# A change to a kernel

A Trainium2 kernel in raw Bass. Each change is traced through the code before it is run; then its result is given, and at the end why.

## The inputs

From the reference program:

~~~python
D_MODEL = 1024
BATCH = 1
SEQ = 256
DEPTH = 2
CONV_CH = D_MODEL // 4
CONV_WIDTH = 31
MOBA_HEADS = 4
MOBA_HEAD_DIM = D_MODEL // 16
MOBA_WIDTH = MOBA_HEADS * MOBA_HEAD_DIM
MOBA_BLOCK = 256
MOBA_TOPK = 3
MOBA_Q_CHUNK = 64
GLA_HEADS = 4
GLA_WIDTH = D_MODEL // 2
GLA_DV = GLA_WIDTH // GLA_HEADS
GLA_DK = GLA_DV // 2
GLA_GATE_RANK = 16
GLA_TAU = 16.0
GLA_CHUNK = 32
MIX_WIDTH = CONV_CH + MOBA_WIDTH + GLA_WIDTH
D_FF = 2816
FFN_CONV_WIDTH = 3
NORM_EPS = 1e-6
NEG_INF = -1e30
COL_A = 2 * CONV_CH
COL_B = 3 * MOBA_WIDTH
COL_C_Q = GLA_HEADS * GLA_DK
COL_C_K = GLA_HEADS * GLA_DK
COL_C_V = GLA_WIDTH
COL_C_G = GLA_GATE_RANK
COL_C_R = GLA_WIDTH
COL_C = COL_C_Q + COL_C_K + COL_C_V + COL_C_G + COL_C_R
IN_COLS = COL_A + COL_B + COL_C
CTX_LEN = 256
GRID_W = 64
HEAD_DIM = 64
N_HEADS = D_MODEL // HEAD_DIM
NA_HEADS = N_HEADS // 2
WA_HEADS = N_HEADS - NA_HEADS
WA_KV_HEADS = max(1, WA_HEADS // 4)
NA_KH = 8
NA_KW = 16
WA_WINDOW = 128
WA_BLOCK = 128
N_MOD = 9
def setup_inputs(seed=0):
    out = dict(first_inputs(seed))
    for name, value in second_inputs(seed + 1).items():
        if name != "x":
            out[name + "_2"] = value
    return out
def setup_inputs(seed=0):
    import zlib
    import numpy as np
    out = dict(_drawn_inputs(seed))
    spreads = {}
    factors = {'conv_b': 2.856,
     'conv_ln_b': 5.712,
     'ffn_conv_b': 2.914,
     'b_ada_2': 2.778,
     'norm_g_2': 8.0,
     'qk_norm_g_2': 8.0,
     'na_rpb_2': 8.0,
     'wa_sink_2': 8.0}
    for name, (base, spread) in spreads.items():
        noise = np.random.default_rng([zlib.crc32(name.encode()), seed]).standard_normal(out[name].shape)
        drawn = base * np.exp(spread * noise) if base else spread * noise
        out[name] = __import__('jax').numpy.asarray(drawn.astype(out[name].dtype))
    for name, factor in factors.items():
        out[name] = (out[name] * factor).astype(out[name].dtype)
    return out
~~~

## The kernel

This version passes the check below. Parts that the changes do not touch are left out, as marked.

~~~python
from contextlib import ExitStack
import numpy as np
import concourse.bass as bass
from concourse import mybir
F32 = mybir.dt.float32
F32R = mybir.dt.float32r
BF16 = mybir.dt.bfloat16
I32 = mybir.dt.int32
ALU = mybir.AluOpType
ACT = mybir.ActivationFunctionType
AX = mybir.AxisListType
P = 128
D = 1024
KT = D // P
SEQ = 256
CTX = 256
DEPTH = 2
FF = 2816
FT = FF // P
PAIRS = FT // 2
TAPS = 31
HALO = TAPS - 1
CHUNK = 32
# ... lines 24 to 29 left out
ADA_RING = 2
GROUPS = ((0, 6), (6, 11))
# ... lines 32 to 72 left out
    def __init__(self, kind, n_units, u, l=0, blk=0, m0=0, pairs=0, ffn=0):
        self.kind, self.n_units, self.u = kind, n_units, u
        self.l, self.blk, self.m0, self.pairs, self.ffn = l, blk, m0, pairs, ffn
def make_plan():
    blocks = []
    total = dict(u=0)
    def add(kind, units, **kw):
        blocks.append(Block(kind, units, total["u"], **kw))
        total["u"] += units
    def ffn(l, blk, groups, which=0):
# ... lines 83 to 97 left out
def first_unit(kind, l, blk=0):
# ... lines 99 to 102 left out
def down_unit(l, blk, ffn, half, j):
    b = next(b for b in PLAN if b.kind == "down" and (b.l, b.blk, b.ffn) == (l, blk, ffn)
             and b.m0 <= j < b.m0 + b.pairs)
    return b.u + half * b.pairs + j - b.m0
# ... lines 107 to 117 stand in the diff
        if blk == 1 and kind == "ffn":
            self.early = 2 * l
        self.tok = count["tok"]
        self.v = count["v"]
        self.upd = count["upd"]
        self.sq = count["sq"]
        self.rs = count["rs"]
        self.sc = count["sc"]
        self.hr = count["hr"]
        self.pair = count["pair"]
        self.grp = count["grp"]
# ... lines 129 to 136 stand in the diff
MIX1_OUT = [1, G, 3, G, 5, G, 7, G, G, 0, 2, 4, 6]
# ... lines 138 to 143 stand in the diff
def make_streams():
# ... lines 145 to 155 stand in the diff
        for name, n in more.items():
            c[name] += n
        return st
    def norm(s, solo, blk, which, l, old):
        add(s, "norm", [G, G, G, G], solo, dict(tok=1, upd=1 if old else 0, sq=3, rs=1, sc=8, hr=8, nm=1), l=l,
            blk=blk, which=which, old=old)
    def ffn(s, solo, l, blk, which):
        steps = []
        for a, b in GROUPS:
            steps += [up_unit(l, blk, which, m, q) for m in range(a, b)
# ... lines 166 to 171 stand in the diff
        u0 = first_unit("in1", l)
        o0 = first_unit("out", l, 1)
        steps = [G if u is G else u0 + u for u in MIX1_UNITS]
        steps += [G] * 6
        steps += [G if u is G else o0 + u for u in MIX1_OUT]
        tok = count["A"]["tok"] + 8
        add("A", "mix1", steps, True, dict(tok=9, sq=3, rs=3, hr=4, grp=4), l=l)
        return Old("A", 2, tok, None)
    def in2(s, l, solo, kv_only, late=False):
# ... lines 181 to 183 left out
        if kv_only:
            steps = ka + [va[0], G, va[1], G, va[2], va[3]] + [kv[0], kv[1], G, G]
        else:
            steps = qa + [ka[0], G, ka[1], G, ka[2], ka[3]] + [va[0], G, va[1], G, va[2], va[3]] + kv
            steps += [qb[0], G, qb[1], G, qb[2], qb[3]] + ([] if late else [G, G])
        n = 2 if kv_only else 4
        return add(s, "in2", steps, solo, dict(tok=5 if kv_only else 9 - late, qk=n, rs=n), l=l, kv_only=kv_only,
                   late=late)
    def att2(s, l, solo, proj):
        add(s, "att2", [G] * (19 if solo else 3 * 18), solo, dict(tok=16 + proj.late, grp=16), l=l, proj=proj)
# ... lines 194 to 200 stand in the diff
        norm("A", True, 1, 1, l, mix1(l))
        old = ffn("A", True, l, 1, 0)
    add("A", "final", [G, G, G], True, dict(tok=1, upd=1, sq=3, rs=1, nm=1), blk=1, old=old)
    for s in "AB":
        old = None
        for l in range(DEPTH):
            last = l == DEPTH - 1
            if s == "B" and last:
                norm(s, False, 2, 0, l, old)
                old = ffn(s, False, l, 2, 0)
# ... lines 211 to 214 left out
            old = ffn(s, False, l, 2, 0)
            norm(s, False, 2, 1, l, old)
            att2(s, l, last, in2(s, l, False, False, last))
            old = out2(s, l, last)
# ... lines 219 to 225 left out
    def __init__(self, s, stage, i, unit):
        self.s, self.stage, self.i, self.unit = s, stage, i, unit
        self.g, self.final, self.ada = None, False, 0
# ... lines 229 to 239 left out
def make_order():
    todo = {s: weave([Visit(s, st, i, u) for st in STAGES[s] for i, u in enumerate(st.steps)]) for s in "AB"}
    joint = next(i for i, v in enumerate(todo["A"]) if not v.stage.solo)
    shared = {v.unit for v in todo["B"] if v.unit is not None}
# ... lines 244 to 286 left out
    at = {}
    for v in order:
# ... lines 289 to 294 left out
        v.final = v.s == "B" or v.unit not in shared
    assert sorted(units) == list(range(TOTAL["u"]))
    return order, units
ORDER, UNITS = make_order()
# ... lines 299 to 304 stand in the diff
            continue
        left = len(st.steps) - v.i
        if st.kind == "mix1":
            v.ada = int(left in (3, 4))
# ... lines 309 to 316 stand in the diff
    assert t == ADA_UNITS, t
place_ada()
def visits_until():
    n = dict(A=0, B=0)
# ... lines 321 to 328 left out
class Group:
    def __init__(self, i, tok, q, keys, v, scale=1.0, causal=None, bias=None, window=None, sink=None, si=0, yi=0,
                 out=None, dst=None):
        self.i, self.tok, self.q, self.keys, self.v, self.scale = i, tok, q, keys, v, scale
        self.causal, self.bias, self.window = causal, bias, window
        self.sink, self.si, self.yi, self.out, self.dst = sink, si, yi, out, dst
        self.nk = SEQ * len(keys)
class Counter:
    def __init__(self):
        self.steps = 0
        self.mm = None
# ... lines 340 to 398 left out
    def __init__(self, new, s):
        self.done = new("done" + s)
        self.evac = new("evac" + s)
        self.upd = new("upd" + s)
        self.fin = new("fin" + s)
        self.squared = new("squared" + s)
        self.summed = new("summed" + s)
        self.stats = new("stats" + s)
        self.var = new("var" + s)
        self.r0 = new("r0" + s)
        self.rstd = new("rstd" + s)
        self.spread = new("spread" + s)
        self.scaled = new("scaled" + s)
        self.h_hi = new("h_hi" + s)
        self.h_ready = new("h_ready" + s)
        self.biased = new("biased" + s)
        self.conv1 = new("conv1" + s)
        self.conv2 = new("conv2" + s)
        self.silued = new("silued" + s)
        self.hid_f32 = new("hid_f32" + s)
        self.hid_hi = new("hid_hi" + s)
        self.hid_ready = new("hid_ready" + s)
        self.qk_sq = new("qk_sq" + s)
        self.vt_in = new("vt_in" + s)
        self.vt_out = new("vt_out" + s)
        self.roped = new("roped" + s)
        self.scores = new("scores" + s)
        self.negmax = new("negmax" + s)
        self.sink_exp = new("sink_exp" + s)
        self.probs_exp = new("probs_exp" + s)
        self.probs = new("probs" + s)
        self.probsT = new("probsT" + s)
        self.probsT_sb = new("probsT_sb" + s)
        self.pv = new("pv" + s)
        self.y_hi = new("y_hi" + s)
class Stream:
    def __init__(self, name, half):
        self.name, self.half = name, half
# ... lines 437 to 439 left out
def build_kernel(nc, xT, ctxT, wstream, adastream, par, const, imask, cond, outT):
    with ExitStack() as ctx:
        K = 1024
        whole = (nc.sbuf_base + 31) // 32 * 32
        base = (whole + 127) // 128 * 128
        SPACE = 207 * K
        ctx.enter_context(nc.sbuf_tensor("whole", [P, SPACE // 4], F32))
        def at(name, off, shape, dt=F32, limit=SPACE):
            size = int(np.prod(shape[1:])) * (2 if dt == BF16 else 4)
            assert off + size <= limit - (base - whole), (name, off, size)
            return nc.alloc_sbuf_tensor_at(name, shape, dt, offset=base + off)
# ... lines 451 to 461 left out
        PAR = sb("PAR", [P, N_PAR])
# ... lines 463 to 466 left out
        GATE = sb("GATE", [P, DEPTH, 3, KT, 2])
        EXPO = sb("EXPO", [P, 16])
        NS = sb("NS", [P, DEPTH, 8])
        S = Semaphores(lambda name: ctx.enter_context(nc.semaphore(name)))
# ... lines 471 to 485 stand in the diff
            s.SQ2 = at("SQ2" + n, arena + 18 * K, [P, 2, 4, SEQ])
            s.VT = at("VT" + n, arena + 4 * K, [P, SEQ])
# ... lines 488 to 496 left out
        A.SQ = [at("SQA0", AA + 30 * K, [P, 4, SEQ]), at("SQA1", AA + 34 * K, [P, 4, SEQ])]
        B.SQ = [at("SQB0", AB + 20 * K, [P, 4, SEQ]), at("SQB1", AB, [P, 4, SEQ])]
# ... lines 499 to 504 stand in the diff
        A.PTS = at("PTSA", AA + 26 * K, [P, 2, 2, 512])
        B.PR = at("PRB", AB + 18 * K, [P, 2, 2, SEQ])
        B.PTS = at("PTSB", AB + 22 * K, [P, 2, 2, SEQ])
        ROT = at("ROT", AA + 34 * K, [P, 4, SEQ])
# ... lines 509 to 516 left out
        QKG = at("QKG", AA + 16 * K, [P, 4, SEQ])
        KD = at("KD", AA + 20 * K, [P, 2, SEQ])
# ... lines 519 to 525 left out
        ST = at("ST", AA + 30 * K, [P, NCH, 2, P])
# ... lines 527 to 530 left out
        HC = at("HC", AA + 46 * K, [P, 2, HALO + SEQ])
        SQ_LN = at("SQ_LN", AA + 46 * K, [P, 2, SEQ])
        AC = at("AC", AA + 49 * K, [P, 2, SEQ])
# ... lines 534 to 544 stand in the diff
            return glue(g.tok) if st.kind == "mix1" else ps(st, g.tok)
        def group_evac(s, st):
            return S.glue if st.kind == "mix1" else s.sem.evac
        def blocks(st, tok):
            return ps(st, tok)[:, :, :].rearrange("p a (b n) -> p (a b) n", n=SEQ)
        def glue_blocks(n):
            return glue(n)[:, :, :].rearrange("p a (b n) -> p (a b) n", n=SEQ)
        def con(name, n):
            o = _par["c_" + name]
            return CON[:, o:o + n]
        def par1(name, i=0, rows=slice(0, P)):
# ... lines 556 to 564 left out
        def wait(eng, sem, value):
            if isinstance(value, int) and value <= 0:
                return
            eng.wait_ge(sem, value)
        def up_token(st, i, m):
            first = st.tok + (i and GROUPS[0][1] - GROUPS[0][0] + 2)
            return first + m - (st.early is not None and i == 0 and m == 0)
        def norm_token(st):
            return st.tok + (st.early is not None and st.which == 1)
# ... lines 574 to 659 left out
        def _(pool):
# ... lines 661 to 680 left out
            def final(s, st):
# ... lines 682 to 685 left out
            def mix1(s, st):
# ... lines 687 to 697 left out
            def ffn(s, st):
                for i in range(len(st.steps)):
# ... lines 700 to 706 stand in the diff
            def in2(s, st):
                parts = qk_parts(s, st)
# ... lines 709 to 715 left out
            def att2(s, st):
                for k in range(len(st.steps)):
                    if st.proj.late and k == 1:
                        root(s, st.proj.rs + 3, 16)
                    yield
# ... lines 721 to 727 stand in the diff
            at_step = {}
            for v in ORDER:
# ... lines 730 to 733 left out
        def _(pe):
            now = Counter()
            def open_token(s, st, tok):
                n = st.ring
                need = tok - n + 1
                if st.fresh and tok < st.tok + n:
                    need = max(need, st.tok)
                    if s is A and st.solo and st.blk == 2:
                        pe.wait_ge(B.sem.evac, COUNT["B"]["tok"])
                if s is B and tok < n:
                    pe.wait_ge(A.sem.evac, STAGES["A"][FIRST_JOINT].tok)
# ... lines 745 to 747 left out
            def weights():
                g = now.visit.g
                pe.wait_ge(S.w_lo, g + 1)
                return W_lo[:, g % RAW, :], W_hi[:, g % HIGH, :]
            def three(out, wl, wh, xl, xh, start, stop):
                pe.matmul(out, wl, xh, start=start, stop=False, skip_group_check=True)
                pe.matmul(out, wh, xl, start=False, stop=False, skip_group_check=True)
                return pe.matmul(out, wh, xh, start=False, stop=stop, skip_group_check=True)
            def plain(s, st, b, q, hw):
                wl, wh = weights()
                for t in range(2):
                    for k in range(4):
                        kt = 4 * (q % 2) + k
                        if t == 0 and q < 2:
                            pe.wait_ge(s.sem.h_ready, hw(kt))
                        c = slice(256 * k + P * t, 256 * k + P * t + P)
                        mm = three(b[:, 2 * (q // 2) + t, :], wl[:, c], wh[:, c], s.H_lo[:, kt, :], s.H_hi[:, kt, :],
                                   kt == 0 and t == 0, kt == 7)
                mm.then_inc(s.sem.done, 1)
# ... lines 767 to 789 left out
            def token(s, st, tok, q):
                wl, wh = weights()
                o = 256 * (q // 2)
                for tt in range(2):
                    out = ps(st, tok)[:, tt, o:o + 256]
                    tk = slice(P * tt, P * tt + P)
                    for k in range(4):
                        kt = 4 * (q % 2) + k
                        c = slice(256 * k, 256 * k + 256)
                        pe.matmul(out, s.H_lo[:, kt, tk], wh[:, c], start=q == 0 and k == 0, stop=False,
                                  skip_group_check=True)
                        pe.matmul(out, s.H_hi[:, kt, tk], wl[:, c], start=False, stop=False, skip_group_check=True)
                        mm = pe.matmul(out, s.H_hi[:, kt, tk], wh[:, c], start=False, stop=kt == KT - 1,
                                       skip_group_check=True)
                mm.then_inc(s.sem.done, 1)
            def stats(s, p, cols, rhs, width):
                for c, tiles in enumerate(cols):
                    for i, b in enumerate(tiles):
                        mm = pe.matmul(p[:, 0, width * c:width * c + width], b, rhs, start=c == 0 and i == 0,
                                       stop=i == len(tiles) - 1, skip_group_check=True)
                mm.then_inc(s.sem.stats, 1)
            def spread(s, rs, outs):
                pe.wait_ge(s.sem.rstd, rs + 1)
                for out, src, rep in outs:
                    if rep == P:
                        mm = pe.transpose(out, src.to_broadcast([P, P]), ident)
                    for h in range(2 if rep == 64 else 0):
                        mm = pe.matmul(out[64 * h:64 * h + 64], src[:, h:h + 1].to_broadcast([P, 64]), ident,
# ... lines 818 to 823 stand in the diff
                    pe.wait_ge(s.sem.summed, 3 * st.nm + i + 1)
                    for tt in range(2):
                        mm = pe.matmul(p[:, 0, tt:tt + 1], s.SQ[kt // 4][:, kt % 4, P * tt:P * tt + P],
                                       con("ones", 1), start=i == 0 and tt == 0, stop=i == 2, skip_group_check=True)
                mm.then_inc(s.sem.stats, 1)
# ... lines 829 to 831 left out
            def norm(s, st):
# ... lines 833 to 847 left out
            def ffn(s, st):
                tok, pair = st.tok, st.pair
                first = True
                for a, b in GROUPS:
                    for m in range(a, b):
# ... lines 853 to 864 left out
                        first = False
                        tok += 1
                    for half in range(2):
                        open_token(s, st, tok)
                        out = blocks(st, tok)
                        for j in range(a, b):
                            wl, wh = weights()
                            pe.wait_ge(s.sem.hid_ready, pair + j + 1)
                            for k in range(2):
                                for t in range(4):
                                    c = slice(512 * k + P * t, 512 * k + P * t + P)
                                    x = slice(SEQ * k, SEQ * k + SEQ)
                                    mm = three(out[:, t, :], wl[:, c], wh[:, c], s.HID[:, j - a, 1, x],
                                               s.HID[:, j - a, 0, x], j == a and k == 0 and t % 2 == 0,
                                               j == b - 1 and k == 1)
# ... lines 880 to 885 stand in the diff
                    if q in (0, 4):
                        open_token(s, st, tok + q // 4)
                    feat(s, st, tok + q // 4, q % 4, h_need)
                    yield
            def scores(s, st, g):
# ... lines 891 to 895 left out
                for n, k in enumerate(g.keys):
                    for h in range(2):
                        b = slice(64 * h, 64 * h + 64)
                        mm = pe.matmul(p[:, h, SEQ * n:SEQ * n + SEQ], g.q[b], k[b], start=True, stop=True,
                                       skip_group_check=True)
# ... lines 901 to 1176 left out
                def at(k, what):
                    if 0 <= k < n:
                        if s is A and what is scores and k == 8:
                            pe.wait_ge(s.sem.roped, st.l + 1)
                            pe.wait_ge(B.sem.evac, KV_READY[st.l])
                        what(s, st, gs[k])
# ... lines 1183 to 1207 left out
            def out2(s, st):
                pe.wait_ge(s.sem.evac, st.tok)
# ... lines 1210 to 1216 stand in the diff
            for n, v in enumerate(ORDER):
                now.visit = v
# ... lines 1219 to 1225 left out
        def _(act):
            def split(g):
# ... lines 1228 to 1233 left out
                act.activation(W_hi[:, g % HIGH, :], W_raw[:, g % RAW, :], ACT.Copy).then_inc(S.w_hi, 1)
            def evacuated(s, tok):
                wait(act, s.sem.evac, tok)
            def squares(s, st):
                if st.old is None and s is A and st.blk == 1:
                    act.wait_ge(S.x_in, 32)
                    for i in range(2):
                        if i == 0:
                            act.activation(s.SQ[0][:, :, :], s.X[:, 0:4, :], ACT.Square).then_inc(s.sem.squared, 1)
                        else:
                            act.activation(s.SQ[1][:, 0:2, :], s.X[:, 4:6, :], ACT.Square).then_inc(s.sem.squared, 1)
                            act.activation(s.SQ[1][:, 2:4, :], s.X[:, 6:8, :], ACT.Square).then_inc(s.sem.squared, 1)
                    return
                if st.old is None:
                    if s is A:
# ... lines 1249 to 1254 stand in the diff
                if st.old is not None:
                    act.wait_ge(s.sem.upd, st.upd + 1)
                act.activation(s.SQ[1][:, 0:2, :], s.X[:, 4:6, :], ACT.Square).then_inc(s.sem.squared, 1)
                if st.old is not None:
                    act.wait_ge(s.sem.evac, st.old.tok + 1)
                act.activation(s.SQ[1][:, 2:4, :], s.X[:, 6:8, :], ACT.Square).then_inc(s.sem.squared, 1)
# ... lines 1261 to 1264 left out
            def early_squares(s, st):
                act.wait_ge(s.sem.evac, st.old.tok)
                early_half(s, st, 0, 4)
                act.activation(s.SQ[0][:, :, :], s.X[:, 0:4, :], ACT.Square).then_inc(s.sem.squared, 1)
# ... lines 1269 to 1298 left out
            def ffn(s, st):
                for i, (a, b) in enumerate(GROUPS):
                    v = st.v + (i and 6 * (GROUPS[0][1] - GROUPS[0][0]))
                    for n in range(6 * (b - a)):
                        m, j = n // 4 - 1, n % 4
                        if 0 <= m < b - a:
                            p = blocks(st, up_token(st, i, m))
                            pair = st.pair + a + m
                            if j == 0:
# ... lines 1308 to 1320 left out
                                else:
                                    wait(act, s.sem.hid_f32, pair)
                                    act.activation(s.SG[:, :].rearrange("p (a b) -> p a b", a=2), p[:, 0:2, :],
                                                   ACT.Silu).then_inc(s.sem.silued, 1)
                            if j == 1 and st.blk == 1:
                                act.wait_ge(s.sem.conv2, 2 * pair + 1)
                                act.activation(s.SG[:, :], flat(U[:, 0:2, :]), ACT.Silu).then_inc(s.sem.silued, 1)
                            if j == 2:
# ... lines 1329 to 1334 stand in the diff
                b = g.i % 2
                p, pr = group_ps(st, g), buffers(s, st)[0]
# ... lines 1337 to 1516 left out
                def at(k, what, *more):
                    if 0 <= k < n:
                        what(s, st, gs[k], *more)
# ... lines 1520 to 1541 left out
                        at(k - 1, y_part)
                        at(k, exp_half, 1)
                    yield
# ... lines 1545 to 1551 stand in the diff
                if 1 <= n <= AHEAD:
                    split(n - 1)
                if n == FIRST_STEPS:
# ... lines 1555 to 1561 left out
                if not conditioned and v.stage.kind == "mix1":
                    act.wait_ge(S.cond_in, 16)
                    act.activation(SC[:, :, :], SC[:, :, :], ACT.Silu).then_inc(S.cond_ready, 1)
                    conditioned = True
        @block.vector
        def _(dve):
            count = Counter()
# ... lines 1569 to 1607 left out
            def variance(s, rs, src, n, size, eps):
                dve.wait_ge(s.sem.stats, rs + 1)
                dve.tensor_scalar(s.V_[:, 0:n], src, 1.0 / size, eps, ALU.mult, ALU.add).then_inc(s.sem.var, 1)
            def refine(s, rs, n):
# ... lines 1612 to 1614 left out
                dve.scalar_tensor_tensor(s.RS[:, 0:n], s.T_[:, 0:n], 1.5, s.R0[:, 0:n], ALU.add, ALU.mult)\
                   .then_inc(s.sem.rstd, 1)
            def release(sem, value, evac, tok):
# ... lines 1618 to 1647 stand in the diff
                step(dve.tensor_tensor(a[:, 0:2, :], a[:, 0:2, :], a[:, 2:4, :], ALU.add))
                dve.tensor_tensor(a[:, 0, :], a[:, 0, :], a[:, 1, :], ALU.add).then_inc(s.sem.summed, 1)
                for i in range(2):
# ... lines 1651 to 1653 left out
            def early_low(s, st, a, b):
                for kt in range(a, b):
                    dve.wait_ge(S.h0_hi, KT * st.early + kt + 1)
# ... lines 1657 to 1659 left out
            def rooted(s, st, b):
                dve.wait_ge(s.sem.done, st.v + 4)
                dve.wait_ge(S.root_out, st.early + 1)
                dve.tensor_tensor(b[:, :, :], b[:, :, :], bcast_mid(ROOT[:, :], 4), ALU.mult).then_inc(S.rooted, 1)
            def norm(s, st):
# ... lines 1665 to 1725 left out
            def ffn(s, st):
                gate = None if st.blk == 1 else (st.l, 2 * st.ffn)
                for i, (a, b) in enumerate(GROUPS):
                    first = st.tok + (i and GROUPS[0][1] - GROUPS[0][0] + 2)
                    v = st.v + (i and 6 * (GROUPS[0][1] - GROUPS[0][0]))
                    for n in range(6 * (b - a)):
# ... lines 1732 to 1736 left out
                        if 0 <= m < b - a:
# ... lines 1738 to 1742 left out
                            if j == 0 and st.blk == 1:
# ... lines 1744 to 1759 left out
                                if a + m == 0:
                                    release(S.root_out, st.early + 1, s.sem.evac, tok + 1)
                            if j == 1:
                                dve.wait_ge(s.sem.silued, pair + 1)
                                out = s.HF[:, m, 1, :]
                                if st.blk == 1:
                                    dve.tensor_tensor(out, s.SG[:, :], flat(U[:, 2:4, :]), ALU.mult)\
                                       .then_inc(s.sem.hid_f32, 1)
                                else:
                                    dve.tensor_tensor(out.rearrange("p (a b) -> p a b", a=2),
                                                      s.SG[:, :].rearrange("p (a b) -> p a b", a=2), p[:, 2:4, :],
                                                      ALU.mult).then_inc(s.sem.hid_f32, 1)
                                    release(s.sem.hid_f32, pair + 1, s.sem.evac, tok)
                            if j == 2:
                                dve.wait_ge(s.sem.hid_hi, pair + 1)
# ... lines 1775 to 1780 stand in the diff
                p = group_ps(st, g)
                x = p[:, :, 0:SEQ]
# ... lines 1783 to 1792 left out
                if g.sink is None and g.scale == 1.0:
                    dve.tensor_reduce(s.NM[:, b, :], sc, AX.X, ALU.max, negate=True).then_inc(s.sem.negmax, 1)
# ... lines 1795 to 2148 left out
                def at(k, what):
                    if 0 <= k < n:
                        what(s, st, gs[k])
# ... lines 2152 to 2185 left out
            def out2(s, st):
                for n in range(8):
                    if n == 7:
                        update(s, st, (st.l, 1), st.tok, 0, st.v + 6)
                    yield
# ... lines 2191 to 2197 stand in the diff
            for n, v in enumerate(ORDER):
                if 2 <= n < 2 + AHEAD:
# ... lines 2200 to 2242 left out
    for half in range(2):
# ... lines 2244 to 2272 left out
        for half in range(2):
# ... lines 2274 to 2278 left out
    at = [0]
# ... lines 2280 to 2287 left out
    for st in PLAN:
# ... lines 2289 to 2342 left out
~~~

## The check

Each version is built for the chip and then run in the instruction-level simulator with its race detector on. The run must end, and the outputs must be finite and agree with the reference within bounds. A version can fail by a data race, a semaphore race, a deadlock, NaN or inf, wrong values, a read of memory that it has not written, or a refusal by the build. The simulator fills memory that was never written with NaN and refuses most reads of bytes that still belong to an earlier tile.

## Change 1, to the kernel above

~~~diff
--- before.py
+++ after.py
@@ -107,11 +107,12 @@
 QB_ORDER = np.concatenate([np.arange(64) + 64 * h for t in range(4) for h in (t, t + 4)])
 class Stage:
     def __init__(self, s, kind, steps, count, solo, ring, fresh, l=0, blk=0, which=0, ffn=0, old=None, kv_only=False,
-                 late=False, proj=None):
+                 late=False, proj=None, side=0, mate=None):
         self.s, self.kind, self.steps = s, kind, steps
         self.solo, self.ring, self.fresh = solo, ring, fresh
         self.l, self.blk, self.which, self.ffn, self.old, self.kv_only = l, blk, which, ffn, old, kv_only
-        self.late, self.proj = late, proj
+        self.late, self.proj, self.side, self.mate = late, proj, side, mate
+        self.place = None
         self.early = None
         if (blk == 1 and kind == "norm" or kind == "mix1") and l + which > 0:
             self.early = 2 * l + which - 1
@@ -129,8 +130,8 @@
         self.qk = count["qk"]
         self.nm = count["nm"]
 class Old:
-    def __init__(self, s, ring, tok, gate):
-        self.s, self.ring, self.tok, self.gate = s, ring, tok, gate
+    def __init__(self, s, ring, tok, gate, side=0, place=None, both=None):
+        self.s, self.ring, self.tok, self.gate, self.side, self.place, self.both = s, ring, tok, gate, side, place, both
 G = None
 MIX1_UNITS = [0, 2, 1, 3, 10, 11, 12, G, 13, 14, 15, 16, 17, 18, G, 4, 5, G, 6, 7, 8, G, 9, G, 19, G, 20, G, 21, G, 22]
 OUT_UNITS = [0, 2, 4, 6, 1, 3, 5, 7]
@@ -138,6 +139,8 @@
 GLUE = 13
 LATE_BIAS = 6
 FIRST_KV = 17
+LEAD = 3
+TAIL = GROUPS[-1][1] - GROUPS[-1][0]
 B_FIRST = {24: 21, 25: 23}
 A_FIRST = {24: 3, 25: 5}
 COPY_FIRST = (4, 10, 16, 18, 23)
@@ -145,11 +148,14 @@
     count = {s: dict(tok=0, v=0, upd=0, sq=0, rs=0, sc=0, hr=0, pair=0, grp=0, qk=0, nm=0) for s in "AB"}
     stages = dict(A=[], B=[])
     mode = dict(A=None, B=None)
+    side = dict(A=0, B=1)
+    both = {}
     def add(s, kind, steps, solo, more, **kw):
         c = count[s]
         mixing = kind == "mix1" or (kind == "norm" and kw["blk"] == 1 and kw["which"] == 0)
         ring = 4 if solo and not mixing else 2
-        st = Stage(s, kind, steps, c, solo, ring, mode[s] is not None and mode[s] != ring, **kw)
+        st = Stage(s, kind, steps, c, solo, ring, mode[s] is not None and mode[s] != ring,
+                   side=side[s], **kw)
         mode[s] = ring
         stages[s].append(st)
         c["v"] += sum(u is not None for u in steps)
@@ -166,6 +172,20 @@
                       for q in ((0, 2, 1, 3) if blk == 1 and m == 0 else range(4))]
             steps += [down_unit(l, blk, which, half, j) for half in range(2) for j in range(a, b)]
         tok = count[s]["tok"] + PAIRS + 2 * len(GROUPS) - 1
+        if blk == 2 and not solo:
+            stages[s][-1].place = 1 if s == "A" else None
+            if s == "A":
+                st = add(s, "ffnj", steps, solo, dict(tok=PAIRS + 2 * len(GROUPS), pair=PAIRS), l=l, blk=blk, ffn=which)
+                both[l, which] = st
+                old = Old(s, 2, tok, (l, 2 * which), st.side, 0, tok)
+            else:
+                mate = both[l, which]
+                st = add(s, "ffnb", steps[:LEAD] + steps[-TAIL:], solo, dict(tok=1), l=l, blk=blk, ffn=which, mate=mate)
+                mate.mate = st
+                old = Old(s, 2, st.tok, (l, 2 * which), mate.side, 1, mate.tok + PAIRS + 2 * len(GROUPS) - 1)
+            stages[s][-1].end = old
+            side[s] = 1 - side[s]
+            return old
         add(s, "ffn", steps, solo, dict(tok=PAIRS + 2 * len(GROUPS), pair=PAIRS), l=l, blk=blk, ffn=which)
         return Old(s, 4 if solo else 2, tok, None if blk == 1 else (l, 2 * which))
     def mix1(l):
@@ -194,7 +214,7 @@
     def out2(s, l, solo):
         o = first_unit("out", l, 2)
         add(s, "out2", [o + u for u in OUT_UNITS], solo, dict(tok=2), l=l)
-        return Old(s, 4 if solo else 2, count[s]["tok"] - 1, (l, 1))
+        return Old(s, 4 if solo else 2, count[s]["tok"] - 1, (l, 1), side[s])
     old = None
     for l in range(DEPTH):
         norm("A", True, 1, 0, l, old)
@@ -299,6 +319,11 @@
 FIRST_STEPS = len(STAGES["A"][0].steps)
 def place_ada():
     t = 0
+    shares = {(0, 0): 2 * 3 * KT, (0, 1): 3 * KT, (1, 0): 2 * 3 * KT}
+    free = {k: [v for v in ORDER if v.stage.kind == "ffnj" and (v.stage.l, v.stage.ffn) == k and v.final] for k in shares}
+    for k, n in shares.items():
+        for i, v in enumerate(free[k]):
+            v.ada = (i + 1) * n // len(free[k]) - i * n // len(free[k])
     for v in ORDER:
         st = v.stage
         if v.unit is None or not v.final or t >= ADA_UNITS:
@@ -309,8 +334,6 @@
         elif st.kind == "ffn" and st.blk == 1:
             n, roomy = (v.i - 24, (1, 3, 5, 6, 7, 9, 11)) if v.i < 36 else (v.i - 56, (1, 3, 5))
             v.ada = int(n in roomy)
-        elif st.kind == "ffn" and st.blk == 2:
-            v.ada = int(left > 4)
         t += v.ada
         if st.kind == "ffn" and st.blk == 1 and st.l == DEPTH - 1 and left == 1:
             assert t == 3 * KT, t
@@ -471,15 +494,16 @@
         A, B = Stream("A", 0), Stream("B", 1)
         streams = dict(A=A, B=B)
         AA, AB = 72 * K + 192, 124 * K + 192
+        HJ = at("HJ", 40 * K + 192, [P, 2, 2, KT, SEQ], F32R)
+        HIDJ = at("HIDJ", AA, [P, 2, (AB - AA) // 4], F32R)
+        HFJ = at("HFJ", AA, [P, 2, (AB - AA) // 4])
         for s, h_at, x_at, arena in ((A, 40 * K + 192, 150 * K + 256, AA), (B, 56 * K + 192, 158 * K + 256, AB)):
             n = s.name
             s.sem = StreamSemaphores(lambda name: ctx.enter_context(nc.semaphore(name)), n)
             s.X = at("X" + n, x_at, [P, KT, SEQ])
-            s.H_hi = at("H_hi" + n, h_at, [P, KT, SEQ], F32R)
-            s.H_lo = at("H_lo" + n, h_at + 8 * K, [P, KT, SEQ], F32R)
+            s.H_hi, s.H_lo = HJ[:, s.half, 0, :, :], HJ[:, s.half, 1, :, :]
             s.TMP = at("TMP" + n, h_at + 8 * K, [P, KT, SEQ])
-            s.HID = at("HID" + n, arena, [P, 6, 2, 512], F32R)
-            s.HF = at("HF" + n, arena, [P, 6, 2, 512])
+            s.HID, s.HF = (x[:, s.half, 0:6 * 1024].rearrange("p (m h n) -> p m h n", m=6, h=2) for x in (HIDJ, HFJ))
             s.Q = at("Q" + n, arena, [P, 8, SEQ])
             s.K = at("K" + n, arena + 8 * K, [P, 5, SEQ])
             s.V = at("V" + n, arena + 13 * K, [P, 2, 640])
@@ -499,6 +523,7 @@
         A.SG = at("SGA", AA + 28 * K, [P, 2 * SEQ])
         B.SG = at("SGB", AB + 24 * K, [P, 2 * SEQ])
         H0_hi, H0_lo = B.H_hi, B.H_lo
+        SGJ = at("SGJ", AA + 24 * K, [P, 2, 2 * SEQ])
         ROOT = at("ROOT", AB, [P, SEQ])
         U = at("U", AA + 24 * K, [P, 4, SEQ])
         A.PR = at("PRA", AA + 18 * K, [P, 2, 2, 512])
@@ -534,11 +559,15 @@
         GG = at("GG", AA + 51 * K, [P, SEQ])
         SQ_MOBA = at("SQ_MOBA", AA, [P, 2, SEQ])
         SQ_GLA = at("SQ_GLA", AA + 30 * K, [P, 4, SEQ])
-        slots = [ctx.enter_context(nc.psum_tensor(f"slot{i}", [P, 2, 512], F32)) for i in range(4)]
+        banks = ctx.enter_context(nc.psum_tensor("banks", [P, 8, 512], F32))
+        slots = [banks[:, 2 * i:2 * i + 2, :] for i in range(4)]
         def ps(st, tok):
             if st.ring == 4:
                 return slots[tok % 4]
-            return slots[tok % 2 + (2 if st.s == "B" else 0)]
+            return slots[2 * st.side + (tok % 2 if st.place is None else st.place)]
+        def shared(st, n):
+            h = 4 * ((st.side + n) % 2)
+            return banks[:, h:h + 4, :]
         def glue(n):
             return slots[2 + n % 2]
         def group_ps(st, g):
@@ -700,7 +729,10 @@
                     if i == LATE_BIAS and st.blk == 1 and st.l == DEPTH - 1:
                         pool.wait_ge(s.sem.done, st.v)
                         bias_table(0)
-                    if i == LATE_BIAS and s is A and st.blk == 2 and st.l == 0 and st.ffn == 1:
+                    yield
+            def ffnj(s, st):
+                for i in range(len(st.steps)):
+                    if i == LATE_BIAS and st.l == 0 and st.ffn == 1:
                         pool.wait_ge(s.sem.done, st.v)
                         bias_table(1)
                     yield
@@ -721,7 +753,8 @@
             def plain(s, st):
                 for _ in st.steps:
                     yield
-            table = dict(norm=norm, final=final, mix1=mix1, ffn=ffn, in2=in2, att2=att2, out2=plain, end=plain)
+            table = dict(norm=norm, final=final, mix1=mix1, ffn=ffn, ffnj=ffnj, ffnb=plain, in2=in2, att2=att2, out2=plain,
+                         end=plain)
             pool.memset(EXPO[:, :], -0.5).then_inc(S.expo_ready, 1)
             pool.memset(AT[:, :, :], 0.0).then_inc(S.at_zero, 1)
             pool.wait_ge(S.expo_ready, 1)
@@ -818,6 +851,10 @@
                                        start=True, stop=True, skip_group_check=True)
                 mm.then_inc(s.sem.spread, 1)
             def norm_sums(s, st):
+                if st.old is not None and st.old.both is not None:
+                    pe.wait_ge(A.sem.evac, st.old.both + (s is B))
+                if st.place is not None:
+                    wait(pe, s.sem.evac, norm_token(st))
                 open_token(s, st, norm_token(st))
                 p = ps(st, norm_token(st))
                 for i, kt in enumerate((0, 4, 6)):
@@ -880,6 +917,93 @@
                             mm.then_inc(s.sem.done, 1)
                             yield
                         tok += 1
+            def joined(out, wl, wh, lo, hi, start, stop):
+                out = out.rearrange("p (s n) -> p s n", s=2)
+                pe.matmul(out, wl, hi, start=start, stop=False, skip_group_check=True)
+                pe.matmul(out, wh, lo, start=False, stop=False, skip_group_check=True)
+                return pe.matmul(out, wh, hi, start=False, stop=stop, skip_group_check=True)
+            def up_part(s, st, q, first):
+                wl, wh = weights()
+                p = shared(st, 0)
+                hw = s.sem.h_ready
+                h0 = (st if s is A else st.mate).hr - 8
+                for t in range(2):
+                    for k in range(4):
+                        kt = 4 * (q % 2) + k
+                        if t == 0 and q < 2:
+                            pe.wait_ge(hw, h0 + kt + 1)
+                        c = slice(256 * k + P * t, 256 * k + P * t + P)
+                        mm = three(p[:, 2 * (q // 2) + t, SEQ * s.half:SEQ * s.half + SEQ], wl[:, c], wh[:, c],
+                                   s.H_lo[:, kt, :], s.H_hi[:, kt, :], s is A and kt == 0, False)
+                mm.then_inc(s.sem.done, 1)
+            def up_both(st, n, q):
+                wl, wh = weights()
+                p = shared(st, n)
+                for t in range(2):
+                    for k in range(4):
+                        kt = 4 * (q % 2) + k
+                        c = slice(256 * k + P * t, 256 * k + P * t + P)
+                        mm = joined(p[:, 2 * (q // 2) + t, :], wl[:, c], wh[:, c], HJ[:, :, 1, kt, :],
+                                    HJ[:, :, 0, kt, :], kt == 0, kt == 7)
+                mm.then_inc(A.sem.done, 1)
+            def hidden(j, low, k):
+                o = 2 * SEQ * (2 * j + low) + SEQ * k
+                return HIDJ[:, :, o:o + SEQ]
+            def down_both(st, n, j, first, last):
+                wl, wh = weights()
+                p = shared(st, n)
+                for k in range(2):
+                    for t in range(4):
+                        c = slice(512 * k + P * t, 512 * k + P * t + P)
+                        mm = joined(p[:, t, :], wl[:, c], wh[:, c], hidden(j, 1, k), hidden(j, 0, k),
+                                    first and k == 0, last and k == 1)
+                mm.then_inc(A.sem.done, 1)
+            def down_part(s, st, old, j, first, last):
+                wl, wh = weights()
+                out = blocks(old, old.tok)
+                for k in range(2):
+                    for t in range(4):
+                        c = slice(512 * k + P * t, 512 * k + P * t + P)
+                        x = slice(SEQ * k, SEQ * k + SEQ)
+                        mm = three(out[:, t, :], wl[:, c], wh[:, c], s.HID[:, j, 1, x], s.HID[:, j, 0, x],
+                                   first and k == 0 and t % 2 == 0, last and k == 1)
+                mm.then_inc(s.sem.done, 1)
+            def ffnj(s, st):
+                for q in range(LEAD):
+                    if q == 2:
+                        pe.wait_ge(A.sem.evac, st.tok)
+                    up_part(A, st, q, q == 0)
+                    yield
+                n, i = 0, LEAD
+                for a, b in GROUPS:
+                    for m in range(a, b):
+                        if n == 1:
+                            pe.wait_ge(B.sem.evac, st.mate.tok)
+                        if n:
+                            pe.wait_ge(A.sem.evac, st.tok + n - 1)
+                        for q in range(LEAD if n == 0 else 0, 4):
+                            up_both(st, n, q)
+                            i += 1
+                            yield
+                        n += 1
+                    for half in range(2):
+                        pe.wait_ge(A.sem.evac, st.tok + n - 1)
+                        for j in range(a, b):
+                            pe.wait_ge(A.sem.hid_ready, st.pair + j + 1)
+                            if i < len(st.steps) - TAIL:
+                                down_both(st, n, j - a, j == a, j == b - 1)
+                            else:
+                                down_part(A, st, st.end, j - a, j == a, j == b - 1)
+                            i += 1
+                            yield
+                        n += 1
+            def ffnb(s, st):
+                for q in range(LEAD):
+                    up_part(B, st.mate, q, False)
+                    yield
+                for j in range(TAIL):
+                    down_part(B, st, st.end, j, j == 0, j == TAIL - 1)
+                    yield
             def out_units(s, st, tok, qs, h_need):
                 for i in qs:
                     q = OUT_UNITS[i]
@@ -1210,7 +1334,8 @@
                 yield from out_units(s, st, st.tok, range(8), None)
             def end(s, st):
                 yield
-            table = dict(norm=norm, final=final, mix1=mix1, ffn=ffn, in2=in2, att2=att2, out2=out2, end=end)
+            table = dict(norm=norm, final=final, mix1=mix1, ffn=ffn, ffnj=ffnj, ffnb=ffnb, in2=in2, att2=att2, out2=out2,
+                         end=end)
             pe.wait_ge(S.head_in, 32)
             pe.wait_ge(S.at_zero, 1)
             at_step = {}
@@ -1249,6 +1374,8 @@
                         act.wait_ge(s.sem.fin, 1)
                     else:
                         act.wait_ge(S.ctx_in, 16)
+                elif st.old.both is not None:
+                    act.wait_ge(A.sem.evac, st.old.both)
                 else:
                     act.wait_ge(s.sem.evac, st.old.tok)
                 act.activation(s.SQ[0][:, :, :], s.X[:, 0:4, :], ACT.Square).then_inc(s.sem.squared, 1)
@@ -1329,6 +1456,27 @@
                                 act.wait_ge(s.sem.hid_f32, pair + 1)
                                 act.activation(s.HID[:, m, 0, :], s.HF[:, m, 1, :], ACT.Copy).then_inc(s.sem.hid_hi, 1)
                         yield
+            def ffnj(s, st):
+                for _ in range(LEAD + 1):
+                    yield
+                n = 0
+                for i, (a, b) in enumerate(GROUPS):
+                    v = st.v + (i and 6 * (GROUPS[0][1] - GROUPS[0][0]))
+                    for k in range(0 if i else LEAD + 1, 6 * (b - a)):
+                        m, j = k // 4 - 1, k % 4
+                        if 0 <= m < b - a:
+                            pair = st.pair + a + m
+                            if j == 0:
+                                act.wait_ge(s.sem.done, v + 4 * m + 4)
+                                wait(act, s.sem.hid_f32, pair)
+                                act.activation(SGJ[:, :, :], shared(st, a + m + 2 * i)[:, 0:2, :], ACT.Silu)\
+                                   .then_inc(s.sem.silued, 1)
+                            if j == 2:
+                                act.wait_ge(s.sem.hid_f32, pair + 1)
+                                o = 4 * SEQ * m
+                                act.activation(HIDJ[:, :, o:o + 2 * SEQ], HFJ[:, :, o + 2 * SEQ:o + 4 * SEQ], ACT.Copy)\
+                                   .then_inc(s.sem.hid_hi, 1)
+                        yield
             def exp_half(s, st, g, h):
                 if h == 0:
                     act.wait_ge(s.sem.negmax, g.i + 1)
@@ -1545,7 +1693,8 @@
             def plain(s, st):
                 for _ in st.steps:
                     yield
-            table = dict(norm=norm, final=final, mix1=mix1, ffn=ffn, in2=in2, att2=att2, out2=plain, end=plain)
+            table = dict(norm=norm, final=final, mix1=mix1, ffn=ffn, ffnj=ffnj, ffnb=plain, in2=in2, att2=att2, out2=plain,
+                         end=plain)
             at_step = {}
             conditioned = False
             for n, v in enumerate(ORDER):
@@ -1618,30 +1767,40 @@
                 dve.wait_ge(sem, value)
                 wait(dve, evac, tok)
                 dve.sem_inc(evac, 1)
-            def update_half(s, st, gate, tok, m, hb):
-                p, kt = ps(st, tok), 4 * m + 2 * hb
+            def update_half(s, b, gate, m, hb):
+                kt = 4 * m + 2 * hb
                 if gate is None:
-                    a = dve.tensor_tensor(s.X[:, kt:kt + 2, :], blocks(st, tok)[:, 2 * hb:2 * hb + 2, :],
-                                          s.X[:, kt:kt + 2, :], ALU.add)
+                    a = dve.tensor_tensor(s.X[:, kt:kt + 2, :], b[:, 2 * hb:2 * hb + 2, :], s.X[:, kt:kt + 2, :],
+                                          ALU.add)
                 else:
                     l, w = gate
                     for t in range(2):
-                        a = dve.scalar_tensor_tensor(s.X[:, kt + t, :], p[:, hb, SEQ * t:SEQ * t + SEQ],
+                        a = dve.scalar_tensor_tensor(s.X[:, kt + t, :], b[:, 2 * hb + t, :],
                                                      GATE[:, l, w, kt + t, s.half:s.half + 1], s.X[:, kt + t, :],
                                                      ALU.mult, ALU.add)
                 return a
             def update(s, st, gate, tok, m, done):
                 dve.wait_ge(s.sem.done, done)
                 wait(dve, s.sem.evac, tok)
-                update_half(s, st, gate, tok, m, 0)
-                update_half(s, st, gate, tok, m, 1).then_inc(s.sem.evac, 1)
+                update_half(s, blocks(st, tok), gate, m, 0)
+                update_half(s, blocks(st, tok), gate, m, 1).then_inc(s.sem.evac, 1)
+            def update_both(st, gate, n, m, done):
+                dve.wait_ge(A.sem.done, done)
+                dve.wait_ge(A.sem.evac, st.tok + n)
+                p = shared(st, n)
+                for s in (A, B):
+                    b = p[:, :, SEQ * s.half:SEQ * s.half + SEQ]
+                    update_half(s, b, gate, m, 0)
+                    a = update_half(s, b, gate, m, 1)
+                a.then_inc(A.sem.evac, 1)
             def finish_update(s, st):
                 if st.old is None:
                     return
                 dve.wait_ge(s.sem.done, st.v)
                 wait(dve, s.sem.evac, st.old.tok)
-                update_half(s, st.old, st.old.gate, st.old.tok, 1, 0).then_inc(s.sem.upd, 1)
-                update_half(s, st.old, st.old.gate, st.old.tok, 1, 1).then_inc(s.sem.evac, 1)
+                b = blocks(st.old, st.old.tok)
+                update_half(s, b, st.old.gate, 1, 0).then_inc(s.sem.upd, 1)
+                update_half(s, b, st.old.gate, 1, 1).then_inc(s.sem.evac, 1)
             def add_squares(s, st):
                 a, b = s.SQ
                 dve.wait_ge(s.sem.squared, st.sq + 1)
@@ -1775,6 +1934,39 @@
                                 dve.tensor_tensor(s.HID[:, m, 1, :], s.HF[:, m, 1, :], s.HID[:, m, 0, :].bitcast(F32),
                                                   ALU.subtract).then_inc(s.sem.hid_ready, 1)
                         yield
+            def ffnj(s, st):
+                gate = (st.l, 2 * st.ffn)
+                for _ in range(LEAD + 1):
+                    yield
+                for i, (a, b) in enumerate(GROUPS):
+                    first = i and GROUPS[0][1] - GROUPS[0][0] + 2
+                    v = st.v + (i and 6 * (GROUPS[0][1] - GROUPS[0][0]))
+                    for k in range(0 if i else LEAD + 1, 6 * (b - a)):
+                        m, j = k // 4 - 1, k % 4
+                        if k == 0 and i:
+                            update_both(st, gate, first - 1, 1, v)
+                        if k == 5 * (b - a):
+                            update_both(st, gate, first + b - a, 0, v + k)
+                        if 0 <= m < b - a:
+                            pair = st.pair + a + m
+                            o = 4 * SEQ * m
+                            if j == 1:
+                                dve.wait_ge(s.sem.silued, pair + 1)
+                                p = shared(st, first + m)
+                                split3 = lambda x: x.rearrange("p t (s n) -> p t s n", s=2)
+                                out = HFJ[:, :, o + 2 * SEQ:o + 4 * SEQ].rearrange("p s (t n) -> p t s n", t=2)
+                                dve.tensor_tensor(out, split3(SGJ[:, :, :]), split3(p[:, 2:4, :]), ALU.mult)\
+                                   .then_inc(s.sem.hid_f32, 1)
+                                release(s.sem.hid_f32, pair + 1, s.sem.evac, st.tok + first + m)
+                            if j == 2:
+                                dve.wait_ge(s.sem.hid_hi, pair + 1)
+                                dve.tensor_tensor(HIDJ[:, :, o + 2 * SEQ:o + 4 * SEQ], HFJ[:, :, o + 2 * SEQ:o + 4 * SEQ],
+                                                  HIDJ[:, :, o:o + 2 * SEQ].bitcast(F32), ALU.subtract)\
+                                   .then_inc(s.sem.hid_ready, 1)
+                        yield
+            def plain(s, st):
+                for _ in st.steps:
+                    yield
             def maxima(s, st, g):
                 dve.wait_ge(s.sem.scores, g.i + 1)
                 b = g.i % 2
@@ -2191,7 +2383,8 @@
             def end(s, st):
                 finish_update(s, st)
                 yield
-            table = dict(norm=norm, final=final, mix1=mix1, ffn=ffn, in2=in2, att2=att2, out2=out2, end=end)
+            table = dict(norm=norm, final=final, mix1=mix1, ffn=ffn, ffnj=ffnj, ffnb=plain, in2=in2, att2=att2, out2=out2,
+                         end=end)
             dve.wait_ge(S.x_in, 32)
             dve.wait_ge(S.head_in, 32)
             at_step = {}
~~~

### Trace

1. Hunks, in order.
- Stage and Old gain `side`, `place`, `mate`, `both`. LEAD = 3, and TAIL = 11 − 6 = 5.
- `ffn` for joint blk 2 becomes `ffnj` (A: 66 units, 15 tokens) and `ffnb` (B: 3 + 5 units, 1 token). Sides flip after each.
- `place_ada` presets shares.
- SBUF: HJ, HIDJ, HFJ and SGJ alias old places. PSUM: one `banks` tensor; `ps` uses side and place.
- Pool: `bias_table(1)` moves to `ffnj`.
- PE: `norm_sums` waits, joined matmuls, `ffnj`, `ffnb`.
- ACT and DVE: `ffnj`, `update_both`, reshaped update helpers. Tables gain the new kinds.

2. SBUF views. HJ is 2·2·8·256·4 = 32 KiB from 40K+192: A hi 40K, A lo 48K, B hi 56K, B lo 64K, the old addresses. HIDJ has 13312 floats per stream, a step of 52 KiB = AB − AA, so stream B starts at AB. Its end is 72K+192+104K, about 176K, under 207K. The slice `0:6 * 1024` reproduces [6, 2, 512]. SGJ takes AA+24K to AA+28K, after HID A and before A.SG at AA+28K. It shares bytes with U (blk 1) and the top of attention's PTSA; ACT's first write waits `s.sem.done, v + 4`, after those stages' PE reads. These placements agree.

3. Operand shapes. `joined` writes 512 fp32 columns, one bank. Its moving operand is [P, 2, 256] with dim 0 over partitions. For pair m, `o = 4 * SEQ * m` = 1024m: hi at o, f32 and low at o+512. `hidden(j, low, k)` starts at 512(2j+low)+256k, the same layout. `split3` views SGJ and PSUM as p t s n, and the output is permuted likewise. VectorE reads one PSUM input only. Nothing here is illegal.

4. First pair's accumulation. Would B's `start=False` add stale data? A's q=0 starts banks 0 and 1 of the half at kt 0; q=2 starts banks 2 and 3. By the Trainium skill's PSUM page, `first_mm` clears the whole bank on the written quadrants, so B's columns 256:512 have clear bits, and B's first matmul there overwrites if it follows A's. Then `up_both` q=3 adds kt 4..7 to both halves. This needs the order A q, B q, then A q=3. `make_order`'s merging is left out; the shared-unit scheme, with A's visits non-final, is consistent with it. B's h_ready wait uses `st.mate.hr - 8`, with `st.mate` passed as st, which resolves to B's ffnb count less its norm's 8: right.

5. PSUM ring of ffnj. Token n lies in half (side+n)%2. Before n, PE waits A.evac ≥ tok+n−1, so token n−2 is free. n=0: A's norm sits at place 1 (banks 2 and 3 of the half) and waited for all older tokens; q 0 and 1 use banks 0 and 1, and q=2 waits `A.sem.evac, st.tok`. n=1 adds B.evac ≥ mate.tok, which frees B's half. n=8 waits tok+7, freeing token 6. n=14 waits tok+13, freeing token 12. All covered.

6. Evacuation counts. Pairs 0..5 release at tok+0..5. k=30 updates n=6 with done v+30. Group 1 k=0 updates n=7 with done v+36. Pairs use n=8..12. k=25 updates n=13 with done v+36+25. n=14 goes to `finish_update`. That makes 15, matching PAIRS + 4. A.done receives 66 and B.done 8, matching `c["v"]`.

7. The tail. A writes `ps(old)` with place 0, B with place 1 and side mate.side: four disjoint banks of the half of n=14. B has no hid_ready wait, but A's visit to the same unit, earlier on PE if shared visits run A first, waited for it. B's `HID[:, j]`, j 0..4, matches A's j − a.

8. Does B's next norm overwrite its own undrained place 1? B tokens: norm 0, ffnb 1, norm 2, in2 3..11, att2 12..27, out2 28 and 29, norm 30, ffnb 31, norm 32. Norms are even, so they use place 0 of the new side, A's drained bank pair: `A.sem.evac, old.both + 1` covers token 14 of A. Token 3 opens with need 2, so B's token 1 is drained. A's next norm waits A.evac ≥ both, which drains n=13 from its new half. The parity makes this hold.

9. X and SQ. B's SQB0 at AB+20K overlays HID pair 5, read last in group 0; ACT waits A.evac ≥ both, hence n=13 done and X kt 0..3 final. SQB1 at AB overlays HID pair 0, still read in the tail; its write follows `upd`, which follows B.done ≥ st.v. The last X half is written in `finish_update`, whose DVE order after n=7 is backed by the A.evac wait before n=13. `update_both` increments once, after B's last write; earlier writes go unsignalled as in `update`, on the same in-order engine.

10. Silu buffers. ACT waits hid_f32 ≥ pair before rewriting SGJ. DVE's release waits for the product, and the product waited silued, so no reader remains when evac rises.

11. Ada shares: 24 by the asserted blk 1 point, then 48 + 24 + 48 gives 144, equal to 9·8·2, and each gate arrives before its layer part. With 66 − 8 = 58 free visits, no visit gets more than one.

12. Deadlock. PE's B norm waits on A's finish on DVE; that needs A.done and A.evac, and A's norm visit must precede B's statistics in ORDER. The merge lines are left out, but by the printed `v.final` A leads on the shared units. The move to solo att2 with A on side 1 and B on side 0 depends on lines left out too; printed `fresh` only orders A's evac, so some doubt stays.

13. Weighing: no printed line breaks. The riskiest access is the reuse of both PSUM halves with A-only counters, closed by `pe.wait_ge(B.sem.evac, st.mate.tok)` on entry and `old.both + (s is B)` on exit. Left-over risk lies in the unseen ordering and the solo transition. The forecast is a pass.

Verdict before the run: it passes the check (chance of passing: 73 in 100).

### Result

The version passed the check. It also gave the right result on a Trainium2 chip.

## Why change 1 passed

A near version failed with a data race:

~~~text
PsumBankConflict: PSUM bank conflict (core 0): DVE READ(banks) and the earlier PE WRITE(banks) both use PSUM bank 0, partitions 0-31, and nothing orders them: the earlier instruction is PE instruction #6691 and engine DVE is only synchronized with PE instructions through #6676.
Prior Instruction I-9091 :  PE Matmult out=[dt.float32@banks_set+256:[[4096, 128], [1, 256]]] in=[dt.float32r@HIDJ_64_set+15616:[[26624, 128], [1, 256]], dt.float32r@W_hi_49_set+1536:[[4096, 128], [1, 128]]] start_tensor_calc=False stop_tensor_calc=False tile_size=(128, 128) tile_position=(0, 0) 
[cut]
~~~

From that version to this one (the hunks that bear on the fault; 3 others are left out):

~~~diff
--- before.py
+++ after.py
@@ -131,7 +131,6 @@
         self.nm = count["nm"]
 class Old:
-    def __init__(self, s, ring, tok, gate, side=0, both=None):
-        self.s, self.ring, self.tok, self.gate, self.side, self.both = s, ring, tok, gate, side, both
-        self.upper = False
+    def __init__(self, s, ring, tok, gate, side=0, place=None, both=None):
+        self.s, self.ring, self.tok, self.gate, self.side, self.place, self.both = s, ring, tok, gate, side, place, both
 G = None
 MIX1_UNITS = [0, 2, 1, 3, 10, 11, 12, G, 13, 14, 15, 16, 17, 18, G, 4, 5, G, 6, 7, 8, G, 9, G, 19, G, 20, G, 21, G, 22]
@@ -142,4 +141,5 @@
 FIRST_KV = 17
 LEAD = 3
+TAIL = GROUPS[-1][1] - GROUPS[-1][0]
 B_FIRST = {24: 21, 25: 23}
 A_FIRST = {24: 3, 25: 5}
@@ -174,14 +174,15 @@
         tok = count[s]["tok"] + PAIRS + 2 * len(GROUPS) - 1
         if blk == 2 and not solo:
-            stages[s][-1].upper = s == "A"
+            stages[s][-1].place = 1 if s == "A" else None
             if s == "A":
                 st = add(s, "ffnj", steps, solo, dict(tok=PAIRS + 2 * len(GROUPS), pair=PAIRS), l=l, blk=blk, ffn=which)
                 both[l, which] = st
-                old = Old(s, 2, tok, (l, 2 * which), st.side, (st.side, tok))
+                old = Old(s, 2, tok, (l, 2 * which), st.side, 0, tok)
             else:
                 mate = both[l, which]
-                st = add(s, "ffnb", steps[:LEAD] + steps[-LEAD:], solo, dict(tok=1), l=l, blk=blk, ffn=which, mate=mate)
+                st = add(s, "ffnb", steps[:LEAD] + steps[-TAIL:], solo, dict(tok=1), l=l, blk=blk, ffn=which, mate=mate)
                 mate.mate = st
-                old = Old(s, 2, st.tok, (l, 2 * which), mate.side, (mate.side, mate.tok + PAIRS + 2 * len(GROUPS) - 1))
+                old = Old(s, 2, st.tok, (l, 2 * which), mate.side, 1, mate.tok + PAIRS + 2 * len(GROUPS) - 1)
+            stages[s][-1].end = old
             side[s] = 1 - side[s]
             return old
@@ -564,5 +565,5 @@
             if st.ring == 4:
                 return slots[tok % 4]
-            return slots[2 * st.side + (1 if st.upper else tok % 2)]
+            return slots[2 * st.side + (tok % 2 if st.place is None else st.place)]
         def shared(st, n):
             h = 4 * ((st.side + n) % 2)
@@ -576,9 +577,4 @@
         def blocks(st, tok):
             return ps(st, tok)[:, :, :].rearrange("p a (b n) -> p (a b) n", n=SEQ)
-        def old_blocks(s, old):
-            if old.both is None:
-                return blocks(old, old.tok)
-            h = 4 * old.both[0]
-            return banks[:, h:h + 4, SEQ * s.half:SEQ * s.half + SEQ]
         def glue_blocks(n):
             return glue(n)[:, :, :].rearrange("p a (b n) -> p (a b) n", n=SEQ)
@@ -963,13 +959,13 @@
                                     first and k == 0, last and k == 1)
                 mm.then_inc(A.sem.done, 1)
-            def down_part(s, st, n, j, last):
+            def down_part(s, st, old, j, first, last):
                 wl, wh = weights()
-                p = shared(st, n)
+                out = blocks(old, old.tok)
                 for k in range(2):
                     for t in range(4):
                         c = slice(512 * k + P * t, 512 * k + P * t + P)
                         x = slice(SEQ * k, SEQ * k + SEQ)
-                        mm = three(p[:, t, SEQ * s.half:SEQ * s.half + SEQ], wl[:, c], wh[:, c], s.HID[:, j, 1, x],
-                                   s.HID[:, j, 0, x], False, last and k == 1)
+                        mm = three(out[:, t, :], wl[:, c], wh[:, c], s.HID[:, j, 1, x], s.HID[:, j, 0, x],
+                                   first and k == 0 and t % 2 == 0, last and k == 1)
                 mm.then_inc(s.sem.done, 1)
             def ffnj(s, st):
@@ -995,8 +991,8 @@
                         for j in range(a, b):
                             pe.wait_ge(A.sem.hid_ready, st.pair + j + 1)
-                            if i < len(st.steps) - LEAD:
+                            if i < len(st.steps) - TAIL:
                                 down_both(st, n, j - a, j == a, j == b - 1)
                             else:
-                                down_part(A, st, n, j - a, j == b - 1)
+                                down_part(A, st, st.end, j - a, j == a, j == b - 1)
                             i += 1
                             yield
@@ -1006,7 +1002,6 @@
                     up_part(B, st.mate, q, False)
                     yield
-                a, b = GROUPS[-1]
-                for j in range(b - LEAD, b):
-                    down_part(B, st.mate, PAIRS + 2 * len(GROUPS) - 1, j - a, j == b - 1)
+                for j in range(TAIL):
+                    down_part(B, st, st.end, j, j == 0, j == TAIL - 1)
                     yield
             def out_units(s, st, tok, qs, h_need):
@@ -1804,5 +1799,5 @@
                 dve.wait_ge(s.sem.done, st.v)
                 wait(dve, s.sem.evac, st.old.tok)
-                b = old_blocks(s, st.old)
+                b = blocks(st.old, st.old.tok)
                 update_half(s, b, st.old.gate, 1, 0).then_inc(s.sem.upd, 1)
                 update_half(s, b, st.old.gate, 1, 1).then_inc(s.sem.evac, 1)
~~~

It could most easily have broken at the tail of the joined FFN, where A and B each add the last five down units on their own visits and DVE updates each stream on its own `done` count.

In the near version both tails went through `p = shared(st, n)`, `p[:, t, SEQ * s.half:SEQ * s.half + SEQ]`: the same four banks, A in columns 0 to 255 and B in 256 to 511. A's `finish_update` waits `dve.wait_ge(s.sem.done, st.v)` and then reads its columns, but B's matmuls into the same banks raise only B's `done`. The message fits. Output `banks_set+256` is B's half of bank 0. `HIDJ` offset 15616 is 13312 + 2304, B's block 2, which was the first of its three tail blocks. DVE was ordered only through #6676, and the write is #6691. The DVE instruction is not named; A's `finish_update` is likely.

Now the tail covers all five blocks of the second half, so it starts a fresh accumulation, and `out = blocks(old, old.tok)` puts A at place 0 and B at place 1: two banks each. The PSUM page of the Trainium skill states the rule: engines collide by bank and quadrant, even on disjoint columns. The message reports the same kind of bank conflict.

The trace in hindsight. The forecast was right. Step 7 decided it: "four disjoint banks" is the true protection, but it was not set against A's DVE read during B's writes, and step 13 named another access as riskiest.

Step 2 is false in "the top of attention's PTSA": PTSA starts at AA+26K, so SGJ (AA+24K to AA+28K) covers its first 2 KiB, and the last 2 KiB of PRA.

Step 12 does not mention that the printed `fresh` branch also has `pe.wait_ge(B.sem.evac, COUNT["B"]["tok"])`, but that wait needs `st.blk == 2`. `att2` is added without `blk`, so its `blk` is 0, and for the solo `att2` stage `fresh` does order only A's evac, as the step says.

Steps 4, 7 and 12 rested on the left-out merging; step 11's "each gate arrives before its layer part" was a guess. The pass found no fault on these points in the order built.

To carry over. When two streams share PSUM banks by column halves and each is read on its own semaphore, check every bank for the other stream's matmuls still in flight, because disjoint columns of one bank and quadrant still collide.
